# A change to a kernel

A Trainium2 kernel in Tile. Each change is traced through the code before it is run; then its result is given, and at the end why.

## The inputs

From the reference program:

~~~python
D_MODEL = 1024
BATCH = 1
SEQ = 512
DEPTH = 2
CHUNK = 64
N_A_LAYERS = DEPTH // 2
N_B_LAYERS = DEPTH - N_A_LAYERS
A_HEADS = 4
A_DV = D_MODEL // A_HEADS
A_DQK = A_DV // 2
A_QK_W = A_HEADS * A_DQK
A_V_W = A_HEADS * A_DV
A_PROJ = 2 * A_QK_W + 2 * A_V_W + 2 * A_HEADS
B_HEADS = 16
B_DH = D_MODEL // B_HEADS
B_KV_PROJ = 2 * D_MODEL + B_HEADS
Q_BLOCK = 128
D_FF = 4 * D_MODEL
EPS = 1e-6
kernel_name = "yoco_mlstm_fox_adaln_encoder"
_drawn_inputs = setup_inputs
def setup_inputs(seed: int = 0) -> dict:
    key = jax.random.key(seed)
    ks = jax.random.split(key, 17)
    f32 = jnp.float32
    nrm = lambda k, shape: jax.random.normal(k, shape, f32)
    d = D_MODEL
    return {
        "x": nrm(ks[0], (BATCH, SEQ, d)),
        "c": nrm(ks[1], (BATCH, d)),
        "ada_w": nrm(ks[2], (DEPTH, d, 6 * d)) * (0.5 * d ** -0.5),
        "ada_b": nrm(ks[3], (DEPTH, 6 * d)) * 0.02,
        "a_w_in": nrm(ks[4], (N_A_LAYERS, d, A_PROJ)) * d ** -0.5,
        "a_b_i": nrm(ks[5], (N_A_LAYERS, A_HEADS)) * 0.1,
        "a_b_f": jnp.linspace(3.0, 6.0, A_HEADS, dtype=f32)[None, :] + 0.1 * nrm(ks[6], (N_A_LAYERS, A_HEADS)),
        "a_head_gain": 1.0 + 0.02 * nrm(ks[7], (N_A_LAYERS, A_HEADS, A_DV)),
        "a_w_out": nrm(ks[8], (N_A_LAYERS, A_V_W, d)) * A_V_W ** -0.5,
        "kv_gain": 1.0 + 0.02 * nrm(ks[9], (d,)),
        "b_w_kv": nrm(ks[10], (d, B_KV_PROJ)) * d ** -0.5,
        "b_fg_bias": jnp.linspace(1.0, 5.0, B_HEADS, dtype=f32) + 0.1 * nrm(ks[11], (B_HEADS,)),
        "b_w_q": nrm(ks[12], (N_B_LAYERS, d, d)) * d ** -0.5,
        "b_w_out": nrm(ks[13], (N_B_LAYERS, d, d)) * d ** -0.5,
        "mlp_w1": nrm(ks[14], (DEPTH, d, D_FF)) * d ** -0.5,
        "mlp_w2": nrm(ks[15], (DEPTH, D_FF, d)) * D_FF ** -0.5,
        "final_gain": 1.0 + 0.02 * nrm(ks[16], (d,)),
    }
def setup_inputs(seed=0):
    import zlib
    import numpy as np
    out = dict(_drawn_inputs(seed))
    spreads = {}
    factors = {'a_b_i': 8.0, 'a_head_gain': 8.0, 'kv_gain': 8.0, 'final_gain': 2.857}
    for name, (base, spread) in spreads.items():
        noise = np.random.default_rng([zlib.crc32(name.encode()), seed]).standard_normal(out[name].shape)
        drawn = base * np.exp(spread * noise) if base else spread * noise
        out[name] = __import__('jax').numpy.asarray(drawn.astype(out[name].dtype))
    for name, factor in factors.items():
        out[name] = (out[name] * factor).astype(out[name].dtype)
    return out
~~~

## The kernel

This version passes the check below.

~~~python
from contextlib import ExitStack
import concourse.bass as bass
import concourse.tile as tile
from concourse import mybir
from concourse._compat import with_exitstack
from concourse.masks import make_identity
F32 = mybir.dt.float32
F32R = mybir.dt.float32r
BF16 = mybir.dt.bfloat16
AF = mybir.ActivationFunctionType
ALU = mybir.AluOpType
AX = mybir.AxisListType
P = 128
D = 1024
S = 512
NJ = D // P
NT = S // P
EPS = 1e-6
HA, DQK, DV = 4, 128, 256
HB, DH = 16, 64
QSCALE = DQK ** -0.5
KSCALE = DH ** -0.5
NEG = -1.0e30
GSLOT = 2 * (DV + 2)
FILL = [(2, 2, 2, 2)] * 6 + [(0, 1, 1, 1), (1, 1, 1, 0)]
MID = 4
RATES = (1.0, 3.2, 1.05)
C_ADAB, C_HG, C_KV, C_FG, C_C, C_GA, C_GB = 0, 96, 104, 112, 120, 128, 129
N_COLS = 130
SH1, SC1, G1, SH2, SC2, G2 = range(6)
FULL = slice(0, S)
HALF = [slice(0, 256), slice(256, 512)]
@with_exitstack
def tile_encoder(ctx: ExitStack, tc, x, cols, sel, adaw0, adaw, win, wga, woa, wkv, wgb, wq, wob, w1, w2, out):
    nc = tc.nc
    mm = nc.tensor.matmul
    act = nc.scalar.activation
    dve = nc.vector
    stt = nc.vector.scalar_tensor_tensor
    const = ctx.enter_context(tc.tile_pool(name="const", bufs=1))
    xp = ctx.enter_context(tc.tile_pool(name="xp", bufs=NJ))
    wrp = ctx.enter_context(tc.tile_pool(name="wrp", bufs=4))
    wlp = ctx.enter_context(tc.tile_pool(name="wlp", bufs=5))
    whp = ctx.enter_context(tc.tile_pool(name="whp", bufs=5))
    gp = ctx.enter_context(tc.tile_pool(name="gp", bufs=40))
    sm = ctx.enter_context(tc.tile_pool(name="sm", bufs=16))
    gw = ctx.enter_context(tc.tile_pool(name="gw", bufs=2))
    pp = ctx.enter_context(tc.tile_pool(name="pp", bufs=1, space=bass.MemoryType.PSUM))
    cnt = [0]
    def nm(s):
        cnt[0] += 1
        return f"{s}_{cnt[0]}"
    def slot(dt=F32, n=S, name="g", tag="g"):
        if tag == "g":
            return gp.tile([P, GSLOT], dt, name=nm(name), tag="g")[:, :n]
        return gp.tile([P, S], dt, name=nm(name), tag=tag, bufs=8)[:, :n]
    def temp(name="t"):
        return gp.tile([P, 256], F32, name=nm(name), tag="t", bufs=8)
    def small(n, name="s"):
        return sm.tile([P, 16], F32, name=nm(name), tag="s")[:, :n]
    turn = [0]
    def bank(name, tag):
        return pp.tile([P, S], F32, name=nm(name), tag=tag, bufs={"A": 4, "B": 3, "C": 1}[tag])
    def flip():
        turn[0] ^= 1
        return ("AAAA", "BBBC")[turn[0]]
    nc.scalar.preload_act_table_set("natural_log_exp_and_others")
    col = const.tile([P, N_COLS], F32, name="col")
    nc.sync.dma_start(col, cols)
    xt = [xp.tile([P, S], F32, name=f"x{j}", tag="x") for j in range(NJ)]
    def colv(i, n=1, p0=0, p1=P):
        return col[p0:p1, i:i + n]
    cond = const.tile([P, NJ], F32, name="cond")
    act(cond, colv(C_C, NJ), AF.Exp, scale=-1.0)
    dve.tensor_scalar(cond, cond, 1.0, None, ALU.add)
    dve.reciprocal(cond, cond)
    dve.tensor_tensor(cond, cond, colv(C_C, NJ), op=ALU.mult)
    condb = slot(n=32 * NJ, name="condb").rearrange("p (j o) -> p j o", o=32)
    dve.tensor_copy(condb, cond.rearrange("p (j o) -> p j o", o=1).broadcast_to([P, NJ, 32]))
    ident = const.tile([P, P], F32, name="ident")
    make_identity(nc, ident)
    identb = const.tile([P, P], BF16, name="identb")
    dve.tensor_copy(identb, ident)
    ones_d = const.tile([P, P], F32, name="ones_d")
    nc.gpsimd.memset(ones_d, 1.0 / D)
    ones32 = const.tile([P, 32], F32, name="ones32")
    nc.gpsimd.memset(ones32, 1.0)
    maskb = const.tile([P, P], BF16, name="maskb")
    nc.gpsimd.memset(maskb, 0.0)
    nc.gpsimd.affine_select(maskb, maskb, pattern=[[-1, P]], compare_op=ALU.is_ge, fill=NEG, base=0, channel_multiplier=1)
    eps = const.tile([P, 1], F32, name="eps")
    nc.gpsimd.memset(eps, EPS)
    one = const.tile([P, 1], F32, name="one")
    nc.gpsimd.memset(one, 1.0)
    mod = [const.tile([P, 48], F32, name=f"mod{l}") for l in range(2)]
    omsc = [const.tile([P, 16], F32, name=f"omsc{l}") for l in range(2)]
    def modc(l, v, j):
        return mod[l][:, 8 * v + j:8 * v + j + 1]
    def raw_unit(ap):
        r = wrp.tile([P, 2, S], F32, name=nm("raw"), tag="raw")
        nc.sync.dma_start(r.rearrange("p a b -> p (a b)"), ap)
        return r
    def split(dst_hi, dst_lo, src):
        nc.scalar.copy(dst_hi, src)
        dve.tensor_tensor(dst_lo, src, dst_hi.bitcast(F32), op=ALU.subtract)
    def unit(ap, quiet=False):
        r = raw_unit(ap)
        lo = wlp.tile([P, 2, S], F32R, name=nm("wlo"), tag="wlo")
        hi = whp.tile([P, 2, S], F32R, name=nm("whi"), tag="whi")
        split(hi, lo, r)
        if not quiet:
            tick()
        return hi, lo
    def ada_rows(ps, n=P):
        rows = slot(name="adarow")[0:n]
        nc.scalar.copy(rows, ps[0:n])
        return rows
    def ada_cols(rows, n=P):
        tp = bank("adaT", "C")
        for b in range(4):
            nc.tensor.transpose(tp[:, b * n:(b + 1) * n], rows[:, b * P:(b + 1) * P], ident[0:n, 0:n])
        return tp
    def ada_first(q):
        ps = bank("ada", "C")
        for kp in range(4):
            u = raw_unit(adaw0[q, kp])
            for kk in range(2):
                k = 2 * kp + kk
                c = 32 * (k % 4)
                mm(ps[c:c + 32, :], condb[:, k, :], u[:, kk, :], start=k < 4, stop=k >= 4)
        tp = ada_cols(ada_rows(ps))
        t = small(4, "adat")
        dve.tensor_reduce(t, tp.rearrange("p (b c) -> p b c", c=P)[:, :, 0:P:32], axis=AX.X, op=ALU.add)
        j = 2 * q
        dve.tensor_tensor(mod[0][:, j:j + 2], t[:, 0:2], colv(C_ADAB + j, 2), op=ALU.add)
        stt(omsc[0][:, j:j + 2], t[:, 2:4], 1.0, colv(C_ADAB + 8 + j, 2), op0=ALU.add, op1=ALU.add)
    fill = []
    def ada_dve(l, vs):
        acc, st = {}, {}
        ng = 2 * len(vs)
        n = 32 * ng
        def step(g, kp):
            if kp == 0:
                acc[g] = gp.tile([P, S], F32, name=nm("adaacc"), tag="acc", bufs=4)
            q = 2 * (6 * l + vs[0] - 2) + g
            u = raw_unit(adaw[q // 4, q % 4, kp])
            for kk in range(2):
                k = 2 * kp + kk
                if k == 0:
                    dve.tensor_scalar(acc[g], u[:, kk], cond[:, k:k + 1], None, ALU.mult)
                else:
                    stt(acc[g], u[:, kk], cond[:, k:k + 1], acc[g], op0=ALU.mult, op1=ALU.add)
        def rows():
            ps = bank("ada", "C")
            last = mm(ps[n - 32:n, :], ones32, acc[ng - 1], start=True, stop=True)
            with tc.issue_after(last.ins):
                for g in range(ng - 1):
                    mm(ps[32 * g:32 * g + 32, :], ones32, acc[g], start=True, stop=True)
            st["rows"] = ada_rows(ps, n)
        def finish():
            tp = ada_cols(st["rows"], n)
            o = 8 * vs[0]
            dve.tensor_tensor(
                mod[l][:, o:o + 4 * ng].rearrange("p (c b) -> p c b", b=4),
                tp[:, 0:4 * n].rearrange("p (b q) -> p q b", q=n)[:, 0:n:32, :],
                colv(C_ADAB + 48 * l + o, 4 * ng).rearrange("p (c b) -> p c b", b=4), op=ALU.add)
            for v in vs:
                if v in (SC1, SC2):
                    o = 8 * (v // 3)
                    dve.tensor_scalar(omsc[l][:, o:o + 8], mod[l][:, 8 * v:8 * v + 8], 1.0, None, ALU.add)
        for g in range(ng):
            for kp in range(4):
                fill.append((l, vs[0], lambda g=g, kp=kp: step(g, kp)))
        fill.append((l, vs[0], rows))
        fill.append((l, vs[0], finish))
    rate = [0.0, 0.0]
    def tick():
        rate[1] += rate[0]
        while rate[1] >= 1.0 and fill:
            rate[1] -= 1.0
            fill.pop(0)[2]()
    def need(l, v):
        while fill and fill[0][:2] <= (l, v):
            fill.pop(0)[2]()
    def squares(js, sl, acc=None, add=None):
        new = temp if sl.stop - sl.start <= 256 else slot
        for j in js:
            sq = new(name="sq")
            act(sq, xt[j][:, sl], AF.Square)
            if acc is None:
                acc = sq
            else:
                (add or dve).tensor_tensor(acc, acc, sq, op=ALU.add)
        return acc
    def rstd(sl, acc, r=None):
        n = sl.stop - sl.start
        ps = bank("ms", "C")
        mm(ps[:, :n], ones_d, acc, start=True, stop=True)
        r = r if r is not None else (temp if n <= 256 else slot)(name="rstd")
        act(r, ps[:, :n], AF.Ln, bias=eps)
        act(r, r, AF.Exp, scale=-0.5)
        return r
    low = {}
    def squares_low():
        low["acc"] = squares(range(4), FULL, add=nc.gpsimd)
    def rstd_half(i, r=None):
        acc = squares(range(4, 8), HALF[i], low["acc"][:, HALF[i]])
        return rstd(HALF[i], acc, r)
    def modulated(l, vsh, osc, r, sl, hi, lo, js=range(NJ)):
        n = sl.stop - sl.start
        new = temp if n <= 256 else slot
        for j in js:
            w = new(name="w")
            stt(w, xt[j][:, sl], omsc[l][:, osc + j:osc + j + 1], r, op0=ALU.mult, op1=ALU.mult)
            sh = modc(l, vsh, j)
            act(hi[j][:, sl], w, AF.Identity, bias=sh)
            stt(lo[j][:, sl], w, sh, hi[j][:, sl].bitcast(F32), op0=ALU.add, op1=ALU.subtract)
    def prod3(us, ps, k, m, sl, rhi, rlo):
        wh, wl = us[k // 2]
        kk = k % 2
        c = slice(m * P, (m + 1) * P)
        mm(ps[:, sl], wh[:, kk, c], rlo[k][:, sl], start=k == 0, stop=False)
        mm(ps[:, sl], wl[:, kk, c], rhi[k][:, sl], start=False, stop=False)
        mm(ps[:, sl], wh[:, kk, c], rhi[k][:, sl], start=False, stop=k == NJ - 1)
    def gemm_a(aps, rhi, rlo, evac, halves=False, tag=None, between=None, us=None, mid=None, pre=None):
        us = us or (pre["us"] if pre else [])
        def step(ps, k, m, sl):
            prod3(us, ps, k, m, sl, rhi, rlo)
        sl = HALF[0] if halves else FULL
        tg = tag or flip()
        if mid:
            tg = tg.replace("C", "A")
        ps = [pre["ps"] if pre and m == 0 else bank("ga", tg[m]) for m in range(4)]
        for k in range(NJ):
            if mid and k == MID:
                mid()
            if len(us) <= k // 2:
                us.append(unit(aps[k // 2], halves))
            for m in range(4):
                if not (pre and m == 0 and k < pre["k"]):
                    step(ps[m], k, m, sl)
        for m in range(4):
            evac(m, ps[m], sl)
        if between:
            between()
        if halves:
            sl = HALF[1]
            tg = tag or flip()
            if between:
                for m in range(4):
                    p = bank("ga", tg[m])
                    for k in range(NJ):
                        step(p, k, m, sl)
                    evac(m, p, sl)
            else:
                ps = [bank("ga", tg[m]) for m in range(4)]
                for k in range(NJ):
                    for m in range(4):
                        step(ps[m], k, m, sl)
                for m in range(4):
                    evac(m, ps[m], sl)
    def gemm_b(aps, lhi, llo, evac, halves=False, tag=None, mid=None):
        tg = tag or flip()
        if mid:
            tg = tg.replace("C", "A")
        us = []
        for ts in ((0, 1), (2, 3)) if halves else (range(NT),):
            ps = {t: bank("gb", tg[t]) for t in ts}
            for k in range(NJ):
                if mid and k == MID and ts[0] == 0:
                    mid()
                if len(us) <= k // 2:
                    us.append(unit(aps[k // 2]))
                wh, wl = us[k // 2]
                kk = k % 2
                for t in ts:
                    c = slice(t * P, (t + 1) * P)
                    mm(ps[t], lhi[k][:, c], wl[:, kk], start=k == 0, stop=False)
                    mm(ps[t], llo[k][:, c], wh[:, kk], start=False, stop=False)
                    mm(ps[t], lhi[k][:, c], wh[:, kk], start=False, stop=k == NJ - 1)
            for t in ts:
                evac(t, ps[t])
    def gate_weights(wg, groups):
        G = whp.tile([P, NJ, P], F32R, name=nm("G"), tag="whi")
        nc.gpsimd.memset(G.bitcast(F32), 0.0)
        n = wg.shape[2]
        gr = gw.tile([P, NJ, 16], F32, name=nm("gr"), tag="gr")[:, :, :n]
        nc.sync.dma_start(gr, wg)
        for (c0, c1, o) in groups:
            nc.scalar.copy(G[:, :, o:o + c1 - c0], gr[:, :, c0:c1])
            dve.tensor_tensor(G[:, :, 64 + o:64 + o + c1 - c0], gr[:, :, c0:c1],
                              G[:, :, o:o + c1 - c0].bitcast(F32), op=ALU.subtract)
        return G
    def gates(G, rhi, rlo):
        ps = bank("gate", "B")
        for k in range(NJ):
            mm(ps, G[:, k], rlo[k], start=k == 0, stop=False)
            mm(ps, G[:, k], rhi[k], start=False, stop=k == NJ - 1)
        lo = slot(name="glo")
        nc.scalar.copy(lo[0:64], ps[64:128])
        return ps, lo
    def neg_logf_cumsum(z, n):
        a = slot(name="az")[0:n]
        act(a, z, AF.Abs)
        act(a, a, AF.Exp, scale=-1.0)
        act(a, a, AF.Ln, bias=one[0:n])
        b = slot(name="bz")[0:n]
        act(b, z, AF.Relu, scale=-1.0)
        dve.tensor_tensor(a, a, b, op=ALU.add)
        G = slot(name="G")[0:n]
        on = slot(name="on")[0:n]
        dve.memset(on, 1.0)
        dve.tensor_tensor_scan(G, on, a, 0.0, op0=ALU.mult, op1=ALU.add)
        return G, on
    def out_proj(l, w, yh, yl, between, pre=None):
        for gi in range(2):
            def ev(m, ps, sl, gi=gi):
                j = 4 * gi + m
                stt(xt[j][:, sl], ps[:, sl], modc(l, G1, j), xt[j][:, sl], op0=ALU.mult, op1=ALU.add)
            gemm_a([w[gi, i] for i in range(4)], yh, yl, ev, halves=gi == 1, between=between if gi == 1 else None,
                   pre=None if gi else pre)
            if gi == 0:
                squares_low()
    def mlstm(l, hhi, hlo, G0, uq, between):
        qh, ql, kh, kl = [], [], [], []
        def ev_q(m, ps, sl):
            qh.append(slot(F32R, name="qh", tag="qt"))
            ql.append(slot(F32R, name="ql", tag="qt"))
            act(qh[m], ps, AF.Copy, scale=QSCALE)
            stt(ql[m], ps, QSCALE, qh[m].bitcast(F32), op0=ALU.mult, op1=ALU.subtract)
        def ev_k(m, ps, sl):
            kh.append(slot(F32R, name="kh", tag="kt"))
            kl.append(slot(F32R, name="kl", tag="kt"))
            split(kh[m], kl[m], ps)
        gemm_a([win[0, i] for i in range(4)], hhi, hlo, ev_q, tag="AAAA", us=uq)
        psg, glo = gates(G0, hhi, hlo)
        zz = slot(name="zz")
        stt(zz[0:64], psg[0:64], colv(C_GA, 1, 0, 64), glo[0:64], op0=ALU.add, op1=ALU.add)
        G, on = neg_logf_cumsum(zz[32:36], 4)
        pk = slot(name="pk")
        dve.memset(pk[0:64], 0.0)
        g = pk[0:4]
        dve.tensor_tensor(g, zz[0:4], G, op=ALU.add)
        M = slot(name="M")[0:4]
        dve.tensor_tensor_scan(M, on[0:4], g, 0.0, op0=ALU.mult, op1=ALU.max)
        e = slot(name="e")[0:4]
        dve.tensor_tensor(e, G, M, op=ALU.subtract)
        act(pk[32:36], e, AF.Exp)
        mr = slot(F32R, name="mr")
        dve.memset(mr[0:64].bitcast(F32), 0.0)
        nc.scalar.copy(mr[0:4], M)
        dve.tensor_tensor(mr[32:36], M, mr[0:4].bitcast(F32), op=ALU.subtract)
        tp = bank("gT", "C")
        for t in range(NT):
            nc.tensor.transpose(tp[:, t * 64:(t + 1) * 64], pk[0:64, t * P:(t + 1) * P], ident[0:64, 0:64])
        gc = const.tile([P, NT, 64], F32, name="gc")
        nc.scalar.copy(gc.rearrange("p t c -> p (t c)"), tp[:, :NT * 64])
        gemm_a([win[1, i] for i in range(4)], hhi, hlo, ev_k, tag="AAAA")
        vh, vl, sig = {}, {}, {}
        def ev_v(c):
            def f(t, ps):
                a = slot(F32R, GSLOT, name="vh").rearrange("p (h d) -> p h d", h=2)
                b = slot(F32R, GSLOT, name="vl").rearrange("p (h d) -> p h d", h=2)
                vh[t, c], vl[t, c] = a, b
                split(a[:, :, :DV], b[:, :, :DV], ps.rearrange("p (h d) -> p h d", h=2))
                for dst, val in ((a, 1.0), (b, 0.0)):
                    nc.gpsimd.affine_select(dst[:, :, DV:DV + 2], a[:, :, 0:2].bitcast(F32), pattern=[[0, 2], [0, 2]],
                                            compare_op=ALU.is_gt, fill=val, base=-1, channel_multiplier=0)
            return f
        def ev_o(c):
            def f(t, ps):
                a, s = slot(name="oa"), slot(name="os")
                act(a, ps, AF.Abs)
                dve.tensor_scalar(s, ps, 0.0, None, ALU.min)
                act(a, a, AF.Exp, scale=-1.0)
                act(a, a, AF.Ln, bias=one)
                dve.tensor_tensor(s, s, a, op=ALU.subtract)
                act(s, s, AF.Exp)
                sig[t, c] = s
            return f
        A = {}
        def scores(h):
            mb = bank("mb", "C")
            mm(mb, selr[:, h], mr[0:64], start=True, stop=True)
            for grp in ((0,), (1,), (2, 3)):
                ps = bank("sT", "B")
                W = slot(name="W")
                o = 0
                offs = []
                for j in grp:
                    n = S - j * P
                    ks = slice(j * P, (j + 1) * P)
                    q = slice(j * P, S)
                    mm(ps[:, o:o + n], kh[h][:, ks], ql[h][:, q], start=True, stop=False)
                    mm(ps[:, o:o + n], kl[h][:, ks], qh[h][:, q], start=False, stop=False)
                    mm(ps[:, o:o + n], kh[h][:, ks], qh[h][:, q], start=False, stop=True)
                    act(W[:, o:o + n], mb[:, q], AF.Exp, bias=gc[:, j, h:h + 1], scale=-1.0)
                    nc.gpsimd.affine_select(W[:, o:o + P], W[:, o:o + P], pattern=[[1, P]],
                                            compare_op=ALU.is_ge, fill=0.0, base=0, channel_multiplier=-1)
                    offs.append((j, o))
                    o += n
                dve.tensor_tensor(W[:, :o], ps[:, :o], W[:, :o], op=ALU.mult)
                ah, al = slot(F32R, name="ah"), slot(F32R, name="al")
                split(ah[:, :o], al[:, :o], W[:, :o])
                for j, oo in offs:
                    A[h, j] = (ah, al, oo)
        def mix(h):
            c, hh = h // 2, h % 2
            Dn = small(NT, "Dn")
            sq = small(NT, "ss")
            for i in range(NT):
                ps = bank("num", "B")
                n = DV + 2
                for j in range(i + 1):
                    ah, al, o = A[h, j]
                    b = slice(o + (i - j) * P, o + (i - j + 1) * P)
                    mm(ps[:, :n], ah[:, b], vl[j, c][:, hh], start=j == 0, stop=False)
                    mm(ps[:, :n], al[:, b], vh[j, c][:, hh], start=False, stop=False)
                    mm(ps[:, :n], ah[:, b], vh[j, c][:, hh], start=False, stop=j == i)
                d = slice(hh * DV, (hh + 1) * DV)
                junk = temp(name="junk")
                act(junk, ps[:, :DV], AF.Square, accum_out=sq[:, i:i + 1])
                act(Dn[:, i:i + 1], ps[:, DV:DV + 1], AF.Abs)
                dve.tensor_tensor(sig[i, c][:, d], ps[:, :DV], sig[i, c][:, d], op=ALU.mult)
            dve.tensor_tensor(Dn, Dn, gc[:, :, 32 + h], op=ALU.max)
            dve.reciprocal(Dn, Dn)
            dve.tensor_tensor(sq, sq, Dn, op=ALU.mult)
            dve.tensor_tensor(sq, sq, Dn, op=ALU.mult)
            act(sq, sq, AF.Ln, scale=1.0 / DV, bias=eps)
            act(sq, sq, AF.Exp, scale=-0.5)
            dve.tensor_tensor(sq, sq, Dn, op=ALU.mult)
            for i in range(NT):
                d = slice(hh * DV, (hh + 1) * DV)
                dve.tensor_scalar(sig[i, c][:, d], sig[i, c][:, d], sq[:, i:i + 1], None, ALU.mult)
        yh, yl = [None] * NJ, [None] * NJ
        def ytrans(h):
            for f in range(2 * h, 2 * h + 2):
                ps = bank("yT", "C")
                b = slice((f % 4) * P, (f % 4 + 1) * P)
                for i in range(NT):
                    nc.tensor.transpose(ps[:, i * P:(i + 1) * P], sig[i, h // 2][:, b], ident)
                gn = colv(C_HG + f)
                yh[f], yl[f] = slot(F32R, name="yh", tag="kt"), slot(F32R, name="yl", tag="qt")
                act(yh[f], ps, AF.Copy, scale=gn)
                stt(yl[f], ps, gn, yh[f].bitcast(F32), op0=ALU.mult, op1=ALU.subtract)
        def vg(c):
            gemm_b([win[2 + c, i] for i in range(4)], hhi, hlo, ev_v(c), tag="AAAA", halves=c == 1)
        def og(c):
            gemm_b([win[4 + c, i] for i in range(4)], hhi, hlo, ev_o(c), tag="AAAA")
        vg(0)
        scores(0)
        scores(1)
        og(0)
        mix(0)
        scores(2)
        mix(1)
        scores(3)
        og(1)
        ytrans(0)
        ytrans(1)
        vg(1)
        mix(2)
        mix(3)
        ytrans(2)
        ytrans(3)
        need(l, G1)
        out_proj(l, woa, yh, yl, between)
    def fox(l, khi, klo, rs, mid, between):
        V = {}
        def ev_v(c):
            def f(t, ps):
                V[t, c] = slot(name="V")
                nc.scalar.copy(V[t, c], ps)
            return f
        gemm_b([wkv[2, i] for i in range(4)], khi, klo, ev_v(0), halves=True, mid=mid)
        gemm_b([wkv[3, i] for i in range(4)], khi, klo, ev_v(1))
        psg, glo = gates(gate_weights(wgb, [(0, 16, 0)]), khi, klo)
        zz = slot(name="zz")
        stt(zz[0:16], psg[0:16], colv(C_GB, 1, 0, 16), glo[0:16], op0=ALU.add, op1=ALU.add)
        G, _ = neg_logf_cumsum(zz[0:16], 16)
        Gh, Gl = slot(F32R, name="Gh"), slot(F32R, name="Gl")
        split(Gh[0:16], Gl[0:16], G)
        oh, ol = [None] * NJ, [None] * NJ
        KF, K1, Q1 = {}, {}, {}
        def ev_k(c):
            def f(m, ps, sl):
                KF[4 * c + m] = slot(name="kf")
                nc.scalar.copy(KF[4 * c + m], ps)
            return f
        hhi, hlo = pairs("h")
        for sl, r in zip(HALF, rs):
            modulated(l, SH1, 0, r, sl, hhi, hlo)
        for c in range(2):
            gemm_a([wkv[c, i] for i in range(4)], khi, klo, ev_k(c))
        def halves(a):
            return slice(64 * a, 64 * a + 64), slice(64 - 64 * a, 128 - 64 * a)
        K2 = [[slot(F32R, name="k2", tag="kt") for _ in range(2)] for _ in range(2)]
        Q2 = [[slot(F32R, name="q2", tag="qt") for _ in range(2)] for _ in range(2)]
        for b in range(2):
            for a in range(2):
                oth = halves(a)[1]
                dve.memset(K2[b][a][oth].bitcast(F32), 0.0)
                dve.memset(Q2[b][a][oth].bitcast(F32), 1.0)
        def kprep(pr, a):
            own, oth = halves(a)
            h = 2 * pr + a
            k1, k2 = slot(F32R, name="k1", tag="kt"), K2[pr % 2][a]
            nc.scalar.copy(k1[own], KF[pr][own])
            nc.sync.dma_start(k1[oth].bitcast(F32), k1[own].bitcast(F32))
            nc.gpsimd.tensor_tensor(k2[own], KF[pr][own], k1[own].bitcast(F32), op=ALU.subtract)
            o = oth.start
            nc.sync.dma_start(k2[o:o + 1].bitcast(F32), Gh[h:h + 1].bitcast(F32))
            nc.sync.dma_start(k2[o + 1:o + 2].bitcast(F32), Gl[h:h + 1].bitcast(F32))
            K1[h] = k1
        def qproj(pr):
            st = {}
            def prod(k):
                if k == 0:
                    st["w"] = [w.rearrange("p a b -> p (a b)").rearrange("p (k m) -> p k m", m=P) for w in unit(wq[pr])]
                    st["ps"] = bank("q", "B" if pr == 1 else "C")
                wh, wl = st["w"]
                ps = st["ps"]
                mm(ps, wh[:, k], hlo[k], start=k == 0, stop=False)
                mm(ps, wl[:, k], hhi[k], start=False, stop=False)
                mm(ps, wh[:, k], hhi[k], start=False, stop=k == NJ - 1)
                if k == NJ - 1:
                    qh, ql = slot(F32R, name="qh"), slot(F32R, name="ql")
                    act(qh, ps, AF.Copy, scale=KSCALE)
                    stt(ql, ps, KSCALE, qh.bitcast(F32), op0=ALU.mult, op1=ALU.subtract)
                    for a in range(2):
                        own, oth = halves(a)
                        q1, q2 = slot(F32R, name="q1", tag="qt"), Q2[pr % 2][a]
                        for dst, src in ((q1[own], qh), (q1[oth], ql), (q2[own], qh)):
                            nc.sync.dma_start(dst.bitcast(F32), src[own].bitcast(F32))
                        Q1[2 * pr + a] = q1
            return [lambda k=k: prod(k) for k in range(NJ)]
        pre = {"us": []}
        def outp(k):
            if k == 0:
                pre["ps"] = bank("ga", "C")
            if k % 2 == 0:
                pre["us"].append(unit(wob[0, k // 2]))
            prod3(pre["us"], pre["ps"], k, 0, FULL, oh, ol)
            pre["k"] = k + 1
        LG, PT, OT = {}, {}, {}
        def logits(pr, i):
            n = (i + 1) * P
            ts = slice(i * P, n)
            for a in range(2):
                h = 2 * pr + a
                ps = bank("lg", "A")
                mm(ps[:, :n], Q1[h][:, ts], K1[h][:, :n], start=True, stop=False)
                mm(ps[:, :n], Q2[pr % 2][a][:, ts], K2[pr % 2][a][:, :n], start=False, stop=False)
                mm(ps[:, ts], identb, maskb, start=False, stop=True)
                LG[a, i] = ps
        def softmax(pr, i):
            n = (i + 1) * P
            out = []
            for a in range(2):
                mx, dn = small(1, "mx"), small(1, "dn")
                ps = LG[a, i]
                dve.tensor_reduce(mx, ps[:, :n], axis=AX.X, op=ALU.max, negate=True)
                p = temp(name="p")[:, :n] if n <= 256 else slot(name="p", n=n)
                act(p, ps[:, :n], AF.Exp, bias=mx, accum_out=dn)
                dve.reciprocal(dn, dn)
                dve.tensor_scalar(p, p, dn, None, ALU.mult)
                out.append(p)
            return out
        def transposed(pr, i, p):
            n = (i + 1) * P
            for a in range(2):
                tp = bank("pT", "B")
                for j in range(i + 1):
                    nc.tensor.transpose(tp[:, j * P:(j + 1) * P], p[a][:, j * P:(j + 1) * P], ident)
                t = temp(name="pt") if n <= 256 else slot(name="pt")
                if a:
                    nc.scalar.copy(t[:, :n], tp[:, :n])
                else:
                    dve.tensor_copy(t[:, :n], tp[:, :n])
                PT[pr, i, a] = t
        def weighted(pr, i):
            if i == 0:
                OT[pr] = bank("oT", "B")
            oT = OT[pr]
            ts = slice(i * P, (i + 1) * P)
            for j in range(i + 1):
                for a in range(2):
                    h = 2 * pr + a
                    c = (h % 8) * DH
                    mm(oT[64 * a:64 * a + 64, ts], V[j, h // 8][:, c:c + DH], PT[pr, i, a][:, j * P:(j + 1) * P],
                       start=j == 0, stop=j == i)
            if i == NT - 1:
                oh[pr], ol[pr] = slot(F32R, name="oh"), slot(F32R, name="ol")
                split(oh[pr], ol[pr], oT)
        for pr in range(2):
            for a in range(2):
                kprep(pr, a)
        queue = [f for pr in range(NJ) for f in qproj(pr)]
        for _ in range(NJ):
            queue.pop(0)()
        steps = [(pr, i) for pr in range(NJ) for i in range(NT)]
        logits(*steps[0])
        logits(*steps[1])
        for _ in range(NJ):
            queue.pop(0)()
        queue += [lambda k=k: outp(k) for k in range(6)]
        ready = softmax(*steps[0])
        for n, (pr, i) in enumerate(steps):
            p = ready
            if n + 2 < len(steps):
                logits(*steps[n + 2])
            transposed(pr, i, p)
            if n + 1 < len(steps):
                ready = softmax(*steps[n + 1])
            for _ in range(FILL[pr][i]):
                queue.pop(0)()
            if n:
                weighted(*steps[n - 1])
            if i >= 2 and pr + 2 < NJ:
                kprep(pr + 2, i - 2)
        weighted(*steps[-1])
        out_proj(l, wob, oh, ol, between, pre)
    def mlp(l, hhi, hlo, mid, between):
        for c in range(4):
            uh, ul = [], []
            def ev1(m, ps, sl):
                r = temp(name="r") if sl.stop - sl.start <= 256 else slot(name="r")
                act(r, ps[:, sl], AF.Relu)
                dve.tensor_tensor(r, r, r, op=ALU.mult)
                split(cu[m][0][:, sl], cu[m][1][:, sl], r)
            for gi in range(2):
                tg = ("kt", "qt")[gi] if c % 2 == 0 else "g"
                cu = [(slot(F32R, name="uh", tag=tg), slot(F32R, name="ul", tag=tg)) for _ in range(4)]
                uh += [a for a, _ in cu]
                ul += [b for _, b in cu]
                gemm_a([w1[l, 2 * c + gi, i] for i in range(4)], hhi, hlo, ev1, halves=c == 0 and gi == 0, mid=mid if c == 0 and gi == 0 else None)
            need(l, G2)
            rate[0] = RATES[2]
            for gi in range(2):
                def ev2(m, ps, sl, gi=gi):
                    j = 4 * gi + m
                    stt(xt[j][:, sl], ps[:, sl], modc(l, G2, j), xt[j][:, sl], op0=ALU.mult, op1=ALU.add)
                gemm_a([w2[l, c, gi, i] for i in range(4)], uh, ul, ev2, halves=c == 3 and gi == 1, between=between if c == 3 and gi == 1 else None)
                if c == 3 and gi == 0:
                    squares_low()
    def pairs(name):
        return ([slot(F32R, name=name + "h") for _ in range(NJ)], [slot(F32R, name=name + "l") for _ in range(NJ)])
    hhi, hlo = pairs("h")
    uq = []
    for j in range(NJ):
        nc.sync.dma_start(xt[j], x[:, j])
    r0 = rstd(FULL, squares(range(NJ), FULL))
    for q in range(4):
        ada_first(q)
        if q == 1:
            G0 = gate_weights(wga, [(0, 4, 0), (4, 8, 32)])
        uq.append(unit(win[0, q]))
        modulated(0, SH1, 0, r0, FULL, hhi, hlo, js=(2 * q, 2 * q + 1))
    selr = slot(F32R, name="selr")[0:64].rearrange("p (h m) -> p h m", h=HA)
    seld = slot(name="seld")[0:64]
    nc.sync.dma_start(seld, sel)
    nc.scalar.copy(selr.rearrange("p h m -> p (h m)"), seld)
    for l, vs in ((0, (G1, SH2)), (0, (SC2,)), (0, (G2,)), (1, (SH1, SC1)), (1, (G1, SH2)), (1, (SC2, G2))):
        ada_dve(l, vs)
    rate[0] = RATES[0]
    def norm2(l):
        t = {}
        def half(i):
            if i == 0:
                need(l, SC2)
                t["h"] = pairs("h")
            modulated(l, SH2, 8, rstd_half(i), HALF[i], *t["h"])
        return t, half
    t, half = norm2(0)
    mlstm(0, hhi, hlo, G0, uq, lambda: half(0))
    rate[0] = RATES[1]
    rs = []
    kv = []
    def kvnorm(i):
        if i == 0:
            kv.append([slot(F32R, name="kvh", tag="kt") for _ in range(NJ)])
            kv.append([slot(F32R, name="kvl", tag="qt") for _ in range(NJ)])
        sl = HALF[i]
        r = slot(name="rs", n=256)
        rs.append(rstd_half(i, r))
        for j in range(NJ):
            w = temp(name="w")
            stt(w, xt[j][:, sl], colv(C_KV + j), r, op0=ALU.mult, op1=ALU.mult)
            split(kv[0][j][:, sl], kv[1][j][:, sl], w)
    mlp(0, *t["h"], lambda: half(1), lambda: kvnorm(0))
    need(1, G2)
    t, half2 = norm2(1)
    fox(1, *kv, rs, lambda: kvnorm(1), lambda: half2(0))
    rf = []
    def final(i):
        sl = HALF[i]
        for jp in range(4):
            w = slot(name="o")
            for e in range(2):
                j = 2 * jp + e
                stt(w[:, 256 * e:256 * e + 256], xt[j][:, sl], colv(C_FG + j), rf[i], op0=ALU.mult, op1=ALU.mult)
            (nc.sync, nc.scalar)[jp % 2].dma_start(out[:, 2 * jp:2 * jp + 2, sl], w.rearrange("p (e n) -> p e n", e=2))
    mlp(1, *t["h"], lambda: half2(1), lambda: rf.append(rstd_half(0)))
    rf.append(rstd_half(1))
    final(0)
    final(1)
def _units(w):
    import numpy as np
    k, n = w.shape
    a = w.reshape(k // 256, 2, P, n // S, S).transpose(3, 0, 2, 1, 4)
    return np.ascontiguousarray(a).reshape(n // S, k // 256, P, 2 * S)
def _cols(v):
    import numpy as np
    return np.ascontiguousarray(np.asarray(v).reshape(-1, P).T)
def kernel(x, c, ada_w, ada_b, a_w_in, a_b_i, a_b_f, a_head_gain, a_w_out,
           kv_gain, b_w_kv, b_fg_bias, b_w_q, b_w_out, mlp_w1, mlp_w2, final_gain):
    import numpy as np
    import concourse.bacc as _bacc
    import concourse.tile as _tile
    from concourse import mybir as _mybir
    from concourse.bass_utils import run_bass_kernel_spmd as _run
    n = np.asarray
    x, ada_w, ada_b, a_w_in, a_w_out = n(x), n(ada_w), n(ada_b), n(a_w_in), n(a_w_out)
    b_w_kv, b_w_q, b_w_out, mlp_w1, mlp_w2 = n(b_w_kv), n(b_w_q), n(b_w_out), n(mlp_w1), n(mlp_w2)
    f32 = np.float32
    gcols = np.zeros((P, 2), f32)
    gcols[0:4, 0] = n(a_b_i)[0]
    gcols[32:36, 0] = n(a_b_f)[0]
    gcols[0:16, 1] = n(b_fg_bias)
    cols = np.concatenate([_cols(ada_b[0]), _cols(ada_b[1]), _cols(n(a_head_gain)[0].reshape(-1)), _cols(kv_gain),
                           _cols(final_gain), _cols(n(c)[0]), gcols], axis=1)
    sel = np.zeros((64, HA, P), f32)
    for h in range(HA):
        sel[h, h] = 1.0
        sel[32 + h, h] = 1.0
    def gate_w(w):
        return np.ascontiguousarray(w.reshape(NJ, P, -1).transpose(1, 0, 2))
    arrays = {
        "x": np.ascontiguousarray(x[0].T.reshape(NJ, P, S).transpose(1, 0, 2)),
        "cols": np.ascontiguousarray(cols),
        "sel": sel.reshape(64, HA * P),
        "adaw0": _units(ada_w[0][:, :2048].reshape(D, 2, 4, 256).transpose(0, 2, 1, 3).reshape(D, 2048)),
        "adaw": np.concatenate([_units(ada_w[0][:, 2048:]), _units(ada_w[1])]).reshape(5, 4, 4, P, 2 * S),
        "win": _units(a_w_in[0][:, :3072]),
        "wga": gate_w(a_w_in[0][:, 3072:]),
        "woa": _units(a_w_out[0]),
        "wkv": _units(b_w_kv[:, :2048]),
        "wgb": gate_w(b_w_kv[:, 2048:]),
        "wq": np.ascontiguousarray(b_w_q[0].reshape(NJ, P, NJ, P).transpose(2, 1, 0, 3)).reshape(NJ, P, NJ * P),
        "wob": _units(b_w_out[0]),
        "w1": np.stack([_units(mlp_w1[l]) for l in range(2)]),
        "w2": np.stack([np.stack([_units(mlp_w2[l][1024 * i:1024 * (i + 1)]) for i in range(4)]) for l in range(2)]),
    }
    nc = _bacc.Bacc("TRN2", target_bir_lowering=False, num_devices=1)
    args, feed = [], {}
    for name, a in arrays.items():
        feed[f"in_{name}_dram"] = a
        args.append(nc.dram_tensor(f"in_{name}_dram", a.shape, _mybir.dt.from_np(a.dtype), kind="ExternalInput").ap())
    args.append(nc.dram_tensor("out_0_dram", (P, NJ, S), _mybir.dt.float32, kind="ExternalOutput").ap())
    with _tile.TileContext(nc) as tc:
        tile_encoder(tc, *args)
    r = _run(nc, [feed], core_ids=[0])
    got = np.asarray(r.results[0]["out_0_dram"])
    return np.ascontiguousarray(got.transpose(1, 0, 2).reshape(D, S).T).reshape(1, S, D)
~~~

## The check

Each version is built for the chip and then run in the instruction-level simulator with its race detector on. The run must end, and the outputs must be finite and agree with the reference within bounds. A version can fail by a data race, a semaphore race, a deadlock, NaN or inf, wrong values, a read of memory that it has not written, or a refusal by the build. The simulator fills memory that was never written with NaN and refuses most reads of bytes that still belong to an earlier tile. Tile gives a tile its slot at its first write; tiles of one tag take their slots in the order in which the code first writes them, while other ready work may be reordered; a deadlock over slots is found when the kernel is built.

## Change 1, to the kernel above

~~~diff
--- before.py
+++ after.py
@@ -24,7 +24,7 @@
 GSLOT = 2 * (DV + 2)
 FILL = [(2, 2, 2, 2)] * 6 + [(0, 1, 1, 1), (1, 1, 1, 0)]
 MID = 4
-RATES = (1.0, 3.2, 1.05)
+RATES = (1.0, 1.0, 1.0, 2.8, 1.05)
 C_ADAB, C_HG, C_KV, C_FG, C_C, C_GA, C_GB = 0, 96, 104, 112, 120, 128, 129
 N_COLS = 130
 SH1, SC1, G1, SH2, SC2, G2 = range(6)
@@ -39,7 +39,7 @@
     stt = nc.vector.scalar_tensor_tensor
     const = ctx.enter_context(tc.tile_pool(name="const", bufs=1))
     xp = ctx.enter_context(tc.tile_pool(name="xp", bufs=NJ))
-    wrp = ctx.enter_context(tc.tile_pool(name="wrp", bufs=4))
+    wrp = ctx.enter_context(tc.tile_pool(name="wrp", bufs=3))
     wlp = ctx.enter_context(tc.tile_pool(name="wlp", bufs=5))
     whp = ctx.enter_context(tc.tile_pool(name="whp", bufs=5))
     gp = ctx.enter_context(tc.tile_pool(name="gp", bufs=40))
@@ -123,11 +123,12 @@
     def ada_first(q):
         ps = bank("ada", "C")
         for kp in range(4):
-            u = raw_unit(adaw0[q, kp])
             for kk in range(2):
                 k = 2 * kp + kk
                 c = 32 * (k % 4)
-                mm(ps[c:c + 32, :], condb[:, k, :], u[:, kk, :], start=k < 4, stop=k >= 4)
+                u = slot(name="u", tag=("kt", "qt")[q % 2])
+                nc.sync.dma_start(u, adaw0[q, kp, :, kk * S:kk * S + S])
+                mm(ps[c:c + 32, :], condb[:, k, :], u, start=k < 4, stop=k >= 4)
         tp = ada_cols(ada_rows(ps))
         t = small(4, "adat")
         dve.tensor_reduce(t, tp.rearrange("p (b c) -> p b c", c=P)[:, :, 0:P:32], axis=AX.X, op=ALU.add)
@@ -143,13 +144,14 @@
             if kp == 0:
                 acc[g] = gp.tile([P, S], F32, name=nm("adaacc"), tag="acc", bufs=4)
             q = 2 * (6 * l + vs[0] - 2) + g
-            u = raw_unit(adaw[q // 4, q % 4, kp])
             for kk in range(2):
                 k = 2 * kp + kk
+                u = wrp.tile([P, S], F32, name=nm("araw"), tag="araw", bufs=2)
+                nc.sync.dma_start(u, adaw[q // 4, q % 4, kp, :, kk * S:kk * S + S])
                 if k == 0:
-                    dve.tensor_scalar(acc[g], u[:, kk], cond[:, k:k + 1], None, ALU.mult)
+                    dve.tensor_scalar(acc[g], u, cond[:, k:k + 1], None, ALU.mult)
                 else:
-                    stt(acc[g], u[:, kk], cond[:, k:k + 1], acc[g], op0=ALU.mult, op1=ALU.add)
+                    stt(acc[g], u, cond[:, k:k + 1], acc[g], op0=ALU.mult, op1=ALU.add)
         def rows():
             ps = bank("ada", "C")
             last = mm(ps[n - 32:n, :], ones32, acc[ng - 1], start=True, stop=True)
@@ -170,13 +172,14 @@
                     dve.tensor_scalar(omsc[l][:, o:o + 8], mod[l][:, 8 * v:8 * v + 8], 1.0, None, ALU.add)
         for g in range(ng):
             for kp in range(4):
-                fill.append((l, vs[0], lambda g=g, kp=kp: step(g, kp)))
-        fill.append((l, vs[0], rows))
-        fill.append((l, vs[0], finish))
+                fill.append((l, vs[0], lambda g=g, kp=kp: step(g, kp), False))
+        fill.append((l, vs[0], rows, True))
+        fill.append((l, vs[0], finish, True))
     rate = [0.0, 0.0]
+    held = [""]
     def tick():
         rate[1] += rate[0]
-        while rate[1] >= 1.0 and fill:
+        while rate[1] >= 1.0 and fill and not (fill[0][3] and "C" in held[0]):
             rate[1] -= 1.0
             fill.pop(0)[2]()
     def need(l, v):
@@ -230,12 +233,13 @@
         tg = tag or flip()
         if mid:
             tg = tg.replace("C", "A")
+        held[0] = tg
         ps = [pre["ps"] if pre and m == 0 else bank("ga", tg[m]) for m in range(4)]
         for k in range(NJ):
             if mid and k == MID:
                 mid()
             if len(us) <= k // 2:
-                us.append(unit(aps[k // 2], halves))
+                us.append(unit(aps[k // 2], mid is not None))
             for m in range(4):
                 if not (pre and m == 0 and k < pre["k"]):
                     step(ps[m], k, m, sl)
@@ -263,6 +267,7 @@
         tg = tag or flip()
         if mid:
             tg = tg.replace("C", "A")
+        held[0] = tg
         us = []
         for ts in ((0, 1), (2, 3)) if halves else (range(NT),):
             ps = {t: bank("gb", tg[t]) for t in ts}
@@ -356,6 +361,7 @@
         gc = const.tile([P, NT, 64], F32, name="gc")
         nc.scalar.copy(gc.rearrange("p t c -> p (t c)"), tp[:, :NT * 64])
         gemm_a([win[1, i] for i in range(4)], hhi, hlo, ev_k, tag="AAAA")
+        rate[0] = RATES[1]
         vh, vl, sig = {}, {}, {}
         def ev_v(c):
             def f(t, ps):
@@ -464,6 +470,7 @@
         ytrans(2)
         ytrans(3)
         need(l, G1)
+        rate[0] = RATES[2]
         out_proj(l, woa, yh, yl, between)
     def fox(l, khi, klo, rs, mid, between):
         V = {}
@@ -635,7 +642,7 @@
                 ul += [b for _, b in cu]
                 gemm_a([w1[l, 2 * c + gi, i] for i in range(4)], hhi, hlo, ev1, halves=c == 0 and gi == 0, mid=mid if c == 0 and gi == 0 else None)
             need(l, G2)
-            rate[0] = RATES[2]
+            rate[0] = RATES[4]
             for gi in range(2):
                 def ev2(m, ps, sl, gi=gi):
                     j = 4 * gi + m
@@ -673,7 +680,7 @@
         return t, half
     t, half = norm2(0)
     mlstm(0, hhi, hlo, G0, uq, lambda: half(0))
-    rate[0] = RATES[1]
+    rate[0] = RATES[3]
     rs = []
     kv = []
     def kvnorm(i):
~~~

### Trace

1. The diff, in order.
 - `RATES` grows from three to five entries.
 - `wrp` goes from `bufs=4` to `bufs=3`.
 - `ada_first` loads each `u` as [128,512] from `gp`, tag "kt" or "qt", instead of through `raw_unit`.
 - `step` loads half units under a new tag "araw" (`wrp`, `bufs=2`).
 - `fill` entries gain a fourth field, and a `held` list makes `tick` stop before `rows`/`finish` when the tag string contains "C".
 - `gemm_a` and `gemm_b` write `held[0]`. `gemm_a` is quiet only when `mid` is given, not for every `halves`.
 - `rate[0]` is set at new places with new indices.

2. Space. `raw` is [128,2,512] fp32, 4096 bytes per partition. Before: 4 x 4096 = 16384. After: 3 x 4096 + 2 x 2048 = 16384. "kt" and "qt" keep 8 x 2048 bytes each, so the total does not move.

3. Indices. `adaw0` comes from `_units` of a 1024 x 2048 matrix, shape (4, 4, 128, 1024). The old view was `r[:, kk, :]`, with `a` outer and `b` inner, hence columns kk*512 to kk*512+511. The new slice `kk * S:kk * S + S` takes the same bytes. `adaw` is (5, 4, 4, 128, 1024), and `adaw[q // 4, q % 4, kp, :, ...]` uses all five axes. For l=1, vs=(SC2,G2), g=3: q = 2*(6+4-2)+3 = 19, so indices 4 and 3, in range. The operands remain fp32 SBUF, legal for TensorE and VectorE.

4. `ada_first` slots. Do the eight "kt" tiles of q=0 stay held when q=2 asks for eight more? Each `u` has one reader, `mm(ps[c:c + 32, :], condb[:, k, :], u, ...)`, which precedes q=2 in the code. q=1 and q=3 do the same with "qt". The next users are `ev_q` ("qt") and `ev_k` ("kt"), after all eight matmuls of q=2 and q=3. Every tile's DMA comes before its read. Closed.

5. The accumulation in `ada_first`. k=0..3 start at partitions 0, 32, 64, 96 and k=4..7 add to the same quadrants. The Trainium skill's PSUM page says that a starting matmul clears the bits of its bank in the quadrants it writes, so k=1's clear leaves quadrant 0 alone. The matmuls of one tile keep their order, because each pair on a quadrant depends through `ps`. Splitting the load changes only the moving operand's address.

6. `step` and "araw". Trip k=0: tile, DMA, `tensor_scalar` into `acc[g]`; k=1: second slot, `stt`; k=2 takes the slot read at k=0. The reader of each slot is earlier in the code than its reuse. Could the DMA waiting on that slot stall the weight DMAs on the same queue for ever? The `stt` needs only `cond`, `u` and `acc[g]`. `acc` has 4 slots, and a group uses at most `ng` = 4. The next group's `step` stands in `fill` behind the prior `rows`, whose matmuls are the last readers of `acc`. No later instruction is needed, provided `rows` can get its bank; that is the next question.

7. Bank "C" (one slot). `rows` and `finish` each allocate a C bank. Can one be traced while a GEMM's C tile is open? `tick` runs only in `unit`, and inside a GEMM `held[0]` equals the string that supplied its open banks. With "BBBC", the condition `not (fill[0][3] and "C" in held[0])` stops it. With "AAAA", no C bank of that GEMM exists.
 `gemm_a`'s second half calls `flip()` again without updating `held`. By then `us` holds four units, so no `unit` and no tick follows. `gemm_b` with two halves keeps one string for both and also loads only in the first. With `mid`, C is replaced by A before `held` is set.

8. Ticks outside GEMMs. The top-level `unit(win[0, q])` runs before any `ada_dve`, so `fill` is empty. `qproj` and `outp` call `unit`, `outp` while it holds a C bank, where `held` could be stale. `need(1, G2)` precedes `fox`: the remaining entries have keys up to (1, 4), below (1, 5), so `fill` is empty there. In `mlstm` before `out_proj` all ticking GEMMs are "AAAA", and `scores` and `ytrans` contain no `unit`.

9. Hand run of pops. `mlstm` ticks: k 4, vg(0) 4, og(0) 4, og(1) 4, vg(1) 4, total 20 at rate 1.0. The first group has 16 steps, `rows`, `finish`; these are pops 1 to 18, and two steps of (SC2,) follow. `need(0, G1)` then finds nothing. In `out_proj`, gi=0 takes the first `flip()`, "BBBC": four steps. gi=1 is "AAAA" and now ticks: two steps, `rows`, `finish`. Its `between` calls `need(0, SC2)`, already done. The C tile of gi=0 was evacuated in the code before.

10. `mlp(0)`: c=0 gi=0 has `mid` and is quiet, on "AAAA", then "BBBC" for its second half. gi=1 is "AAAA": 4 x 2.8 = 11.2, so about 11 pops, covering the ten entries of (G2,). `need(0, G2)` follows anyway, with no GEMM open. In later "BBBC" GEMMs a front `rows` is left alone while `rate[1]` grows; a following "AAAA" GEMM pops several at once. `need` has no such guard, but is called between GEMMs, or in `between` after the evacuations.

11. Could a held `finish` starve the 40 "g" slots, since `adarow` lives from `rows` until then? Worst stretch is `mlp(0)` c=1: 16 for the h pairs, 16 for uh/ul, one `adarow`, one r at a time in code order: 34. At c=3 gi=1, h is dead. A margin remains.

12. Values read before written? `modc(0, G1)` is preceded by `need(l, G1)`; SH2/SC2 by `need(l, SC2)` in `half`; G2 by `need(l, G2)`; layer 1 by `need(1, G2)`. Slower or faster rates cannot pass these. `fill[0][:2]` still compares (l, v), and `[2]` is still the function. `RATES[0]` to `RATES[4]` are all within five entries, and no old index 2 is left in `mlp`.

13. Newly ticking `halves` GEMMs hold four whi/wlo pairs through the second half; `step`, `rows` and `finish` take none of those tags. `raw` at three slots is read by the `split` directly after each load, so three suffice.

14. Weighing. No step leaves a fault. The riskiest new access is `rows` taking bank C during ticks that were formerly quiet; the `"C" in held[0]` guard together with `need(1, G2)` before `fox` closes it. The arithmetic is the same. A pass is forecast, with the remaining doubt on slot scheduling.

Verdict before the run: it passes the check (chance of passing: 90 in 100).

### Result

The version passed the check.

## Why change 1 passed

A near version deadlocked:

~~~text
DeadlockException: Deadlock detected!
Tile adaacc_706_3530 (needed by I-3533, InstTensorScalarPtr from kernel.py::152) is waiting for a slot of tag 'acc' of pool 'gp' (bufs=4); all of that tag's slots are held by adaacc_579_2856, adaacc_594_2941, adaacc_623_3110, adaacc_648_3263.
Tile araw_712_3567 (needed by I-3568, InstDMACopy from kernel.py::150) is waiting for a slot of tag 'araw' of pool 'wrp' (bufs=2); all of that tag's slots are held by araw_707_3531, araw_708_3534.
Tile ada_681_3424 (needed by I-3425, InstMatmult from kernel.py::157) is waiting for a slot of tag 'C' of pool 'pp' (bufs=1); all of that tag's slots are held by ga_662_3309.
[cut]
~~~

From that version to this one:

~~~diff
--- before.py
+++ after.py
@@ -25,5 +25,5 @@
 FILL = [(2, 2, 2, 2)] * 6 + [(0, 1, 1, 1), (1, 1, 1, 0)]
 MID = 4
-RATES = (0.0, 1.3, 1.8, 2.0, 1.05)
+RATES = (1.0, 1.0, 1.0, 2.8, 1.05)
 C_ADAB, C_HG, C_KV, C_FG, C_C, C_GA, C_GB = 0, 96, 104, 112, 120, 128, 129
 N_COLS = 130
@@ -173,11 +173,12 @@
         for g in range(ng):
             for kp in range(4):
-                fill.append((l, vs[0], lambda g=g, kp=kp: step(g, kp)))
-        fill.append((l, vs[0], rows))
-        fill.append((l, vs[0], finish))
+                fill.append((l, vs[0], lambda g=g, kp=kp: step(g, kp), False))
+        fill.append((l, vs[0], rows, True))
+        fill.append((l, vs[0], finish, True))
     rate = [0.0, 0.0]
+    held = [""]
     def tick():
         rate[1] += rate[0]
-        while rate[1] >= 1.0 and fill:
+        while rate[1] >= 1.0 and fill and not (fill[0][3] and "C" in held[0]):
             rate[1] -= 1.0
             fill.pop(0)[2]()
@@ -233,4 +234,5 @@
         if mid:
             tg = tg.replace("C", "A")
+        held[0] = tg
         ps = [pre["ps"] if pre and m == 0 else bank("ga", tg[m]) for m in range(4)]
         for k in range(NJ):
@@ -266,4 +268,5 @@
         if mid:
             tg = tg.replace("C", "A")
+        held[0] = tg
         us = []
         for ts in ((0, 1), (2, 3)) if halves else (range(NT),):
~~~

The weak point is bank "C", which has one slot. `rows` and `finish` each take it, and `tick` calls them from `unit`, inside a GEMM whose "BBBC" string may already own that slot. The line `while rate[1] >= 1.0 and fill and not (fill[0][3] and "C" in held[0]):` leaves them in `fill` until a GEMM without "C" or a `need` call.

The near version had no such guard. Its message shows the `ada` matmul waiting for C, held by `ga_662_3309`; a new `adaacc` tile waiting behind four held ones; and a half-unit DMA waiting for "araw". The matmuls in `rows` are the last readers of the accumulators, so later steps piled up behind it. The cut message does not say what the GEMM waited for. Counting names through the code puts that GEMM's last weight tiles before `ada_681_3424` and the blocked `araw_712_3567` in the next GEMM, so its weight loads did not wait behind that DMA. Likely the link is tag "g": `adarow`, first written in `rows`, comes in code order before the `r` tiles that `ev1` needs to evacuate the GEMM. `RATES` differ as well, so the run does not isolate the guard. The deciding rule, that a slot must be released before reuse, is in the message and the code.

The kernel before the change had no guard either. By hand count (not run), its pacing put every `rows` popped by a tick in `mlp(0)` in an "AAAA" GEMM. Only the last `finish` fell in "BBBC", with no step behind it.

On a chip. No chip run of this version is shown, and a pass in the simulator leaves that open.

The trace in hindsight. The forecast was right. Steps 6 and 7 decided it: step 6 tied the "araw" and `acc` chain to whether `rows` gets its bank, and step 7 closed that with the guard. Step 8 covered stale `held` values through `need(1, G2)`. Step 7 is too broad in one place: in `out_proj` of layer 1, `pre["ps"]` is a C bank taken by `outp` and not by the string in `held[0]`, so that GEMM holds C while `held[0]` is "AAAA"; it does no harm, since `fill` is empty by then. Recounted: 20 ticks in `mlstm` before `out_proj`, 18 entries in the first group, 16384 bytes for the `wrp` pool before and after, index 19 as the last `q`, and 34 "g" slots in step 11. The pass settles the doubt about slot scheduling for this build; it does not show that the guard alone, with the near version's rates, would have sufficed (not run).

To carry over. When background work that takes a one-slot PSUM tag is called from inside a GEMM's load loop, check at each call whether that GEMM already holds the slot, and what later loads queue behind the wait.
